# A change to a kernel

A Trainium2 kernel in Tile. Each change is traced through the code before it is run; then its result is given, and at the end why.

## The inputs

From the reference program:

~~~python
D_MODEL = 1024
BATCH = 1
SEQ = 256
DEPTH = 1
HEAD_DIM = 64
HEADS_DIFF = 4
HEADS_MOBA = 8
N_HEADS_TOTAL = HEADS_DIFF + HEADS_MOBA
DIFF_WIDTH = HEADS_DIFF * 2 * HEAD_DIM
MOBA_WIDTH = HEADS_MOBA * HEAD_DIM
MIX_WIDTH = DIFF_WIDTH + MOBA_WIDTH
IN_PROJ_WIDTH = 3 * MIX_WIDTH
DIFF_Q_BLOCK = 128
MOBA_BLOCK = 256
MOBA_TOPK = 3
MOBA_Q_CHUNK = 16
NUM_BUCKETS = 32
MAX_DISTANCE = 2048
N_GROUPS = 4
EXPERTS_PER_GROUP = 8
N_EXPERTS = N_GROUPS * EXPERTS_PER_GROUP
EXPERTS_PER_TOKEN = 2
EXPERT_HIDDEN = 256
DISPATCH_CHUNK = 256
RMS_EPS = 1e-6
NEG_INF = -1e30
kernel_name = 'hybrid_diffattn_moba_hier_moe'
_drawn_inputs = setup_inputs
def setup_inputs(seed: int = 0) -> dict:
    key = jax.random.key(seed)
    ks = jax.random.split(key, 20)
    f32 = jnp.float32
    def nrm(k, shape, scale):
        return jax.random.normal(k, shape, f32) * scale
    def gain(k, shape):
        return 1.0 + 0.05 * jax.random.normal(k, shape, f32)
    return {
        'x': nrm(ks[0], (BATCH, SEQ, D_MODEL), 1.0),
        'norm1_g': gain(ks[1], (DEPTH, D_MODEL)),
        'w_in': nrm(ks[2], (DEPTH, D_MODEL, IN_PROJ_WIDTH), D_MODEL ** -0.5),
        'diff_q_g': gain(ks[3], (DEPTH, HEAD_DIM)),
        'diff_k_g': gain(ks[4], (DEPTH, HEAD_DIM)),
        'lambda_q1': nrm(ks[5], (DEPTH, HEAD_DIM), 0.1),
        'lambda_k1': nrm(ks[6], (DEPTH, HEAD_DIM), 0.1),
        'lambda_q2': nrm(ks[7], (DEPTH, HEAD_DIM), 0.1),
        'lambda_k2': nrm(ks[8], (DEPTH, HEAD_DIM), 0.1),
        'diff_sub_g': gain(ks[9], (DEPTH, 2 * HEAD_DIM)),
        'moba_q_g': gain(ks[10], (DEPTH, HEAD_DIM)),
        'moba_k_g': gain(ks[11], (DEPTH, HEAD_DIM)),
        'rel_bias': nrm(ks[12], (NUM_BUCKETS, N_HEADS_TOTAL), 0.5),
        'w_out': nrm(ks[13], (DEPTH, MIX_WIDTH, D_MODEL), MIX_WIDTH ** -0.5),
        'norm2_g': gain(ks[14], (DEPTH, D_MODEL)),
        'router_group': nrm(ks[15], (DEPTH, D_MODEL, N_GROUPS), D_MODEL ** -0.5),
        'router_expert': nrm(ks[16], (DEPTH, N_GROUPS, D_MODEL, EXPERTS_PER_GROUP), D_MODEL ** -0.5),
        'w_gate': nrm(ks[17], (DEPTH, N_EXPERTS, D_MODEL, EXPERT_HIDDEN), D_MODEL ** -0.5),
        'w_up': nrm(ks[18], (DEPTH, N_EXPERTS, D_MODEL, EXPERT_HIDDEN), D_MODEL ** -0.5),
        'w_down': nrm(ks[19], (DEPTH, N_EXPERTS, EXPERT_HIDDEN, D_MODEL), EXPERT_HIDDEN ** -0.5),
    }
def setup_inputs(seed=0):
    import zlib
    import numpy as np
    out = dict(_drawn_inputs(seed))
    spreads = {}
    factors = {'lambda_q1': 8.0, 'moba_q_g': 3.675, 'moba_k_g': 3.434}
    for name, (base, spread) in spreads.items():
        noise = np.random.default_rng([zlib.crc32(name.encode()), seed]).standard_normal(out[name].shape)
        drawn = base * np.exp(spread * noise) if base else spread * noise
        out[name] = __import__('jax').numpy.asarray(drawn.astype(out[name].dtype))
    for name, factor in factors.items():
        out[name] = (out[name] * factor).astype(out[name].dtype)
    return out
~~~

## The kernel

This version passes the check below. Parts that the changes do not touch are left out, as marked.

~~~python
from contextlib import ExitStack
import numpy as np
import concourse.bass as bass
import concourse.tile as tile
from concourse import mybir
from concourse._compat import with_exitstack
F32 = mybir.dt.float32
F32R = mybir.dt.float32r
BF16 = mybir.dt.bfloat16
I32 = mybir.dt.int32
U32 = mybir.dt.uint32
AF = mybir.ActivationFunctionType
ALU = mybir.AluOpType
AX = mybir.AxisListType
PSUM = bass.MemoryType.PSUM
DRAM = bass.MemoryType.DRAM
P = 128
S = 256
D = 1024
NC = S // P
KC = D // P
HD = 64
E = 32
HID = 256
CAP = 32
EPS = 1e-6
LAMBDA_INIT = 0.8 - 0.6 * float(np.exp(-0.3 * 0))
RING = 16
SPLIT = 4
LATE, LATE2 = 4, 2
SLOTS = RING + LATE + LATE2
CUTS = (0,256,512,768,896,1024)
OVER_E = 28
ROWS_Q = 4
A_COLS = {}
_n = 0
for _name, _w in (("ident", P), ("g1", KC), ("gq", 2), ("gk", 2), ("sub", 1), ("g2", KC), ("g2p", KC),
                  ("iota", E), ("iota1", CAP), ("tri", P), ("router", KC * 40), ("lam", 4 * HD)):
    A_COLS[_name] = (_n, _n + _w)
    _n += _w
A_KEPT, A_LAM = A_COLS["tri"][0], A_COLS["lam"][0]
NB = 384
@with_exitstack
def hybrid_layer_kernel(ctx: ExitStack, tc: tile.TileContext, x, xt, w_in, w_out, w_gate, w_up, w_down, smalls, relb, out):
    nc = tc.nc
    ring = ctx.enter_context(tc.tile_pool(name="ring", bufs=RING))
    per = ctx.enter_context(tc.tile_pool(name="per", bufs=1))
    dram = ctx.enter_context(tc.tile_pool(name="dram", bufs=1, space=DRAM))
    sm = per.tile([P, A_KEPT], F32, name="sm")
    x2 = per.tile([P, NC, D], F32, name="x2")
    rstd = per.tile([P, NC], F32, name="rstd")
    neglam = per.tile([P, 1], F32, name="neglam")
    def col(name, i=None):
        a, b = A_COLS[name]
        return sm[:, a:b] if i is None else sm[:, a + i : a + i + 1]
    ident = col("ident")
# ... lines 57 to 59 left out
    zeros = per.tile([P, P], BF16, name="zeros")
    nc.vector.memset(zeros, 0.0)
    def rows4(w, r0, c0):
        return w[r0 : r0 + 512, c0 : c0 + 512].rearrange("(k p) f -> p k f", p=P)
# ... lines 64 to 67 left out
    for grp in range(2):
        for nh in range(2):
            units.append((rows4(w_out, grp * 512, nh * 512), 4, 1))
    place = {e: [0, 0, 0] for e in range(E)}
    def expert_unit(e, i):
        src = (w_gate, w_up, w_down)[i][e]
        place[e][i] = len(units)
        if i < 2:
            units.append((src.rearrange("(p k) f -> p k f", p=P), KC, 1))
        else:
            units.append((src.rearrange("(k p) f -> p k f", p=P), 2, 1))
    for e in range(E):
        expert_unit(e, 0)
# ... lines 81 to 86 left out
    units[0] = (*units[0][:2], 2)
    tiles = []
    early = {"units": 2}
    used = {"ring": [], "late": [], "late2": []}
    size = {"ring": RING, "late": LATE, "late2": LATE2}
    pools = {"ring": ring}
    LATE_AT = (30, 31, 32, 33)
    def home(j):
        if j >= 16 + SLOTS:
            return home(j - SLOTS)
        if j in LATE_AT:
            return "late"
        return "late2" if j >= 16 + RING + LATE else "ring"
    def fill(i, limit=len(units)):
        while len(tiles) < limit:
            j = len(tiles)
            h = home(j)
            if h not in pools:
                return
            cap = size[h] - (3 if h == "ring" and over_at - RING <= i < over_at else 0)
            if len(used[h]) >= cap and used[h][len(used[h]) - cap] >= i:
                return
            src, k, parts = units[j]
            t = pools[h].tile([P, 2048], F32, name=f"u{j}", tag=h)
            tv = t.rearrange("p (k f) -> p k f", k=k)
            for q in range(parts):
                if j == 0:
                    ks = slice(q * k // parts, (q + 1) * k // parts)
                    nc.sync.dma_start(tv[:, ks], src[:, ks])
                    xt_load(2, 4) if q == 0 else xt_load(4, 8)
                elif j < len(units) - 1:
                    nc.sync.dma_start(tv, src)
                else:
                    for a, b in zip(CUTS, CUTS[1:]):
                        nc.sync.dma_start(tv[:, :, a:b], src[:, :, a:b])
            tiles.append(t)
            used[h].append(j)
    def unit(i, low=None):
        fill(i if low is None else low, max(i + 1, early["units"]))
        return tiles[i]
    def rms_scale(ss, n, width, out_ap, pool):
        v = pool.tile([P, width], F32, name="rv", tag="rv", bufs=2)
        nc.vector.tensor_scalar(v, ss, 1.0 / n, EPS, op0=ALU.mult, op1=ALU.add)
        y0 = pool.tile([P, width], F32, name="ry", tag="ry", bufs=2)
        nc.scalar.activation(y0, v, AF.Ln)
        nc.scalar.activation(y0, y0, AF.Exp, scale=-0.5)
        t = pool.tile([P, width], F32, name="rt", tag="rt", bufs=2)
        nc.vector.tensor_tensor(t, y0, y0, op=ALU.mult)
        nc.vector.tensor_tensor(t, t, v, op=ALU.mult)
        nc.vector.tensor_scalar(t, t, -0.5, 1.5, op0=ALU.mult, op1=ALU.add)
        nc.vector.tensor_tensor(out_ap, y0, t, op=ALU.mult)
    def keep_warm(n, tag):
        if n:
            t = ps.tile([P, 512], F32, name="warm", tag=tag)
        for _ in range(n):
            nc.tensor.matmul(t, zeros, zeros.unsqueeze(1).broadcast_to([P, 4, P]), start=True, stop=True)
    mix = ExitStack()
    work = ExitStack()
    pm = work.enter_context(tc.tile_pool(name="pm", bufs=1, side="right"))
    ps = ctx.enter_context(tc.tile_pool(name="ps", bufs=2, space=PSUM))
    with ExitStack() as att:
        pq = att.enter_context(tc.tile_pool(name="pq", bufs=1))
        tiny = att.enter_context(tc.tile_pool(name="tiny", bufs=4))
        pa = att.enter_context(tc.tile_pool(name="pa", bufs=1))
        pw = att.enter_context(tc.tile_pool(name="pw", bufs=2))
        pd = att.enter_context(tc.tile_pool(name="pd", bufs=1))
        pb = att.enter_context(tc.tile_pool(name="pb", bufs=2))
        xhs = [p.tile([P, KC // 2, S], F32R, name="xh") for p in (pd, pm)]
        xls = [p.tile([P, KC // 2, S], F32R, name="xl") for p in (pd, pm)]
        qT = pq.tile([P, 4, S], F32, name="qT")
        kT = pq.tile([P, 4, S], F32, name="kT")
        rb = pb.tile([33, 12 + NB], F32, name="rb", tag="bias", bufs=3)
        rsb = pb.tile([12, NB], F32, name="rsb", tag="bias", bufs=3)
        rdr = dram.tile([12, NB], F32, name="rdr")
        gks = tiny.tile([P, 2], F32, name="gks", tag="gks", bufs=1)
        gsub = tiny.tile([P, 1], F32, name="gsub", tag="gsub", bufs=1)
        state = {}
        xts = [t.rearrange("p k t -> p (k t)") for t in (qT, kT)]
        def xt_load(a, b):
            half, j = divmod(a, KC // 2)
            nc.sync.dma_start(xts[half][:, j * S : (j + b - a) * S], xt[:, a * S : b * S])
        def x_split(k):
            half, j = divmod(k, KC // 2)
            src = xts[half][:, j * S : (j + 1) * S]
            h = xhs[half][:, j, :]
            nc.scalar.activation(h, src, AF.Copy, scale=col("g1", k))
            nc.vector.scalar_tensor_tensor(xls[half][:, j, :], src, col("g1", k), h.bitcast(F32),
                                           op0=ALU.mult, op1=ALU.subtract)
        def x_norm():
            for c in range(NC):
                sq = pa.tile([P, D], F32, name="sq", tag="vt")
                ss = tiny.tile([P, 1], F32, name="ss", tag="ss")
                nc.scalar.activation(sq, x2[:, c, :], AF.Square, accum_out=ss)
                rms_scale(ss, D, 1, rstd[:, c : c + 1], tiny)
        def scalars():
            lsc = tiny.tile([P, HD], F32, name="lsc", tag="lsc", bufs=1)
            ls = tiny.tile([P, 2], F32, name="ls", tag="ls", bufs=1)
            for i in range(2):
                a = i * 2 * HD
                nc.vector.tensor_tensor(lsc, lam[:, a : a + HD], lam[:, a + HD : a + 2 * HD], op=ALU.mult)
                nc.vector.tensor_reduce(ls[:, i : i + 1], lsc, axis=AX.X, op=ALU.add)
            nc.scalar.activation(ls, ls, AF.Exp)
            nc.vector.scalar_tensor_tensor(neglam, ls[:, 1:2], -LAMBDA_INIT, ls[:, 0:1], op0=ALU.add, op1=ALU.subtract)
            nc.vector.scalar_tensor_tensor(gks, col("gq"), HD**-0.5, col("gk"), op0=ALU.mult, op1=ALU.mult)
            nc.vector.tensor_scalar(gsub, col("sub"), 1.0 - LAMBDA_INIT, None, op0=ALU.mult)
        def bias_table():
            pb = ps.tile([P, 512], F32, name="pb", tag="tr")
            nc.tensor.matmul(pb[:12, :NB], rb[:, :12], rb[:, 12:], start=True, stop=True)
            nc.vector.tensor_copy(rsb, pb[:12, :NB])
            nc.sync.dma_start(rdr, rsb)
        def bias_loads():
            state["bias"] = [bias_tile(h0, nc.sync) for h0 in (0, 2, 4)]
        def bias_tile(h0, eng):
            t = pb.tile([P, 2, 256], F32, name="bias", tag="bias", bufs=3)
            src = bass.AP(tensor=rdr.tensor, offset=rdr.offset + h0 * NB, ap=[[1, P], [NB, 2], [1, 256]])
            eng.dma_start(t, src)
            return t
        def stage(u, k):
            raw = unit(u)[:, k * 512 : (k + 1) * 512]
            hi = pm.tile([P, 512], F32R, name="hi", tag="hi", bufs=SPLIT)
            lo = pm.tile([P, 512], F32R, name="lo", tag="lo", bufs=SPLIT)
            nc.scalar.activation(hi, raw, AF.Copy)
            (nc.gpsimd if u * 4 + k in (0,3,) else nc.vector).tensor_tensor(lo, raw, hi.bitcast(F32), op=ALU.subtract)
            return hi, lo
        def product_calls(hls, c, k0, first, last, pp, cols=slice(0, 512)):
            pp = pp[:, : cols.stop - cols.start]
            for kk, (hi, lo) in enumerate(hls):
                half, k = divmod(k0 + kk, KC // 2)
                ah = xhs[half][:, k, c * P : (c + 1) * P]
                al = xls[half][:, k, c * P : (c + 1) * P]
                for i, (a, w) in enumerate(((ah, hi), (al, hi), (ah, lo))):
                    yield lambda a=a, w=w, kk=kk, i=i: nc.tensor.matmul(
                        pp, a, w[:, cols], start=first and kk == 0 and i == 0, stop=last and kk == len(hls) - 1 and i == 2)
        def products(*args):
            for call in product_calls(*args):
                state["mm"] = call()
        def new_pp():
            return [ps.tile([P, 512], F32, name="pp", tag="pp") for _ in range(NC)]
        def post_qk(pps, g):
            ss = tiny.tile([P, NC, 8], F32, name="ssq", tag="ssq")
            raws = []
            for c in range(NC):
                raw = pb.tile([P, 8, HD], F32, name="qk", tag="qk", bufs=2)
# ... lines 230 to 234 left out
            for c in range(NC):
                sq = ps.tile([P, 512], F32, name="sq", tag="lg")
                nc.scalar.activation(sq, raws[c].rearrange("p h d -> p (h d)"), AF.Square)
                nc.vector.tensor_reduce(ss[:, c, :], sq.rearrange("p (h d) -> p h d", h=8), axis=AX.X, op=ALU.add)
            r = tiny.tile([P, NC, 8], F32, name="rq", tag="rq")
# ... lines 240 to 243 left out
        def heads_transposed(raws, dst, gscale):
            for c in range(NC):
                pt = ps.tile([P, 512], F32, name="pt", tag="tr")
                flat = raws[c].rearrange("p h d -> p (h d)")
                for j in range(4):
                    nc.tensor.transpose(pt[:, j * P : (j + 1) * P], flat[:, j * P : (j + 1) * P], ident)
                nc.scalar.activation(
                    dst[:, :, c * P : (c + 1) * P], pt.rearrange("p (j t) -> p j t", j=4), AF.Copy,
                    scale=1.0 if gscale is None else gscale)
        def post_v(pps):
            state["vt"] = dst = pa.tile([P, NC, 512], F32, name="vt", tag="vt")
            for c in range(NC):
                nc.scalar.activation(dst[:, c, :], pps[c], AF.Copy, scale=rstd[:, c : c + 1])
        def backward(ap):
            (ps_, pn), (_, n_) = ap.ap
            return bass.AP(tensor=ap.tensor, offset=ap.offset + n_ - 1, ap=[[ps_, pn], [-1, n_]])
        def step_a(g, hp):
            bt = state["bias"][hp // 2 if g == 0 else 2 + hp]
            lgs = [ps.tile([P, 512], F32, name="lg", tag="lg") for _ in range(2)]
            n = pw.tile([P, 2, 384], F32, name="n", tag="n", bufs=2)
# ... lines 264 to 270 left out
            for c in range(NC):
                nk = (c + 1) * P
                cs = slice(c * P, c * P + nk)
                mn = tiny.tile([P, 2], F32, name="mn", tag="mn")
                s = tiny.tile([P, 2], F32, name="s", tag="s")
# ... lines 276 to 281 left out
                rr = tiny.tile([P, 2], F32, name="rr", tag="rr")
# ... lines 283 to 286 left out
                else:
                    nc.vector.tensor_copy(state["rinv"][:, c, hp : hp + 1], rr[:, 0:1])
                    f = tiny.tile([P, 1], F32, name="f", tag="f")
                    nc.vector.scalar_tensor_tensor(f, s[:, 0:1], neglam, rr[:, 1:2], op0=ALU.mult, op1=ALU.mult)
                    nc.vector.scalar_tensor_tensor(n[:, 0, cs], n[:, 1, cs], f, n[:, 0, cs], op0=ALU.mult, op1=ALU.add)
        def step_b(g, hp):
            for m in range(1 if g == 0 else 2):
                pt = ps.tile([P, 512], F32, name="pt", tag="tr")
                for i in range(3):
                    nc.tensor.transpose(pt[:, i * P : (i + 1) * P], state[("n", g, hp)][:, m, i * P : (i + 1) * P], ident)
                w = pw.tile([P, 384], F32, name="wT", tag="wT", bufs=4)
                if m == 0:
                    nc.scalar.activation(w, pt[:, :384], AF.Copy)
                else:
                    nc.vector.tensor_copy(w, pt[:, :384])
                state[("wT", g, hp, m)] = w
        def step_c(g, hp):
# ... lines 304 to 310 left out
            at = ps.tile([P, 512], F32, name="at", tag="av")
# ... lines 312 to 321 left out
        def begin():
            state["av"] = [ps.tile([P, 512], F32, name="av", tag="av") for _ in range(NC)]
            state["rinv"] = tiny.tile([P, NC, 4], F32, name="rinv", tag="rinv")
        def finish():
            r = state["rinv"]
            r2 = tiny.tile([P, NC, 4], F32, name="r2", tag="r2")
            ss = tiny.tile([P, NC, 4], F32, name="ssa", tag="ssa")
            yt = pa.tile([P, NC, 512], F32, name="y", tag="vt")
# ... lines 330 to 336 left out
                nc.vector.tensor_reduce(ss[:, c, :], state["av"][c].rearrange("p (h d) -> p h d", h=4), axis=AX.X, op=ALU.add)
# ... lines 338 to 341 left out
        def transposed():
            for c in range(NC):
                flat = state["y"][c].rearrange("p h d -> p (h d)")
                pt = ps.tile([P, 512], F32, name="pt", tag="tr")
                for j in range(4):
                    nc.tensor.transpose(pt[:, j * P : (j + 1) * P], flat[:, j * P : (j + 1) * P], ident)
                pv = pt.rearrange("p (j t) -> p j t", j=4)
                h = xhs[0][:, :, c * P : (c + 1) * P]
                l = xls[0][:, :, c * P : (c + 1) * P]
                nc.scalar.activation(h, pv, AF.Copy, scale=gsub)
                nc.vector.scalar_tensor_tensor(l, pv, gsub, h.bitcast(F32), op0=ALU.mult, op1=ALU.subtract)
# ... lines 353 to 361 left out
        lam = pw.tile([P, 2, 384], F32, name="n", tag="n", bufs=2).rearrange("p m t -> p (m t)")[:, : 4 * HD]
        nc.sync.dma_start(lam, smalls[:, A_LAM : A_LAM + 4 * HD])
        def all_units():
            early["units"] = len(units)
        def attention(g, hp):
            return lambda: step_a(g, hp), lambda: step_b(g, hp), lambda: step_c(g, hp)
        (a0, b0, c0), (a1, b1, c1), (a2, b2, c2), (a3, b3, c3) = [attention(0, hp) for hp in range(4)]
        (d0, e0, f0), (d1, e1, f1), (d2, e2, f2), (d3, e3, f3) = [attention(1, hp) for hp in range(4)]
        def more_bias():
            state["bias"].append(bias_tile(2 * len(state["bias"]), nc.gpsimd))
# ... lines 372 to 379 left out
        def staged(i):
            for j in range(2 * i + SPLIT - 2, 2 * i + SPLIT):
                if j < 64:
                    ahead.append(stage(j // 4, j % 4))
            return [ahead.pop(0) for _ in range(2)]
# ... lines 385 to 410 left out
        for nh in range(2):
# ... lines 412 to 421 left out
    pools["late"] = ctx.enter_context(tc.tile_pool(name="late", bufs=LATE, reuse_waits="tile"))
    xq = ctx.enter_context(tc.tile_pool(name="xq", bufs=1, reuse_waits="tile"))
    x2q = xq.tile([P, NC, KC, P], F32, name="x2q")
    rt = ctx.enter_context(tc.tile_pool(name="rt", bufs=1, reuse_waits="tile"))
    ss2 = rt.tile([P, NC, 3], F32, name="ss2")
    xr = mix.enter_context(tc.tile_pool(name="xr", bufs=1, reuse_waits="tile"))
    tr = xr.tile([P, A_LAM - A_KEPT], F32, name="tr")
    nc.gpsimd.dma_start(tr, smalls[:, A_KEPT:A_LAM])
    tri = xr.tile([P, P], BF16, name="tri")
# ... lines 431 to 434 left out
    pls = [ps.tile([P, 512], F32, name="pl", tag="lg") for _ in range(NC)]
    sel = [{} for _ in range(NC)]
    def small(name, w, dt=F32, pool=None, tag=None, bufs=2):
        return (pool or rt).tile([P, w], dt, name=name, tag=tag or name, bufs=bufs)
    def added(c, n0, n, pp):
        for h in range(0, n, 256):
            dst = x2[:, c, n0 + h : n0 + h + 256]
            nc.vector.tensor_tensor(dst, dst, pp[:, h : h + 256], op=ALU.add)
            a = (n0 + h) // KC
            nc.gpsimd.tensor_copy(x2q[:, c, :, a : a + 256 // KC], dst.rearrange("t (p k) -> t k p", k=KC))
    def turned(c, n0, n, m):
        calls, xTs = [], []
        for h in range(n // m):
            pt = ps.tile([P, 512], F32, name="pt", tag="tr")[:, :m]
            src = x2[:, c, n0 + h * m : n0 + (h + 1) * m]
            dst = xr.tile([P, 2, P], F32, name="xT", tag="xT", bufs=3)
            def call(j, src=src, pt=pt, dst=dst, h=h):
                r = nc.tensor.transpose(pt[:, j * P : (j + 1) * P], src[:, j * P : (j + 1) * P], ident)
                if j == m // P - 1:
                    flat = dst.rearrange("p j t -> p (j t)")[:, :m]
                    if h == 1:
                        nc.vector.tensor_copy(flat, pt)
                    else:
                        nc.scalar.activation(flat, pt, AF.Copy)
                return r
# ... lines 460 to 463 left out
    def routed(c, n0, xTs):
        for j, (xT, i) in enumerate(xTs):
            k = n0 // P + j
            yield lambda k=k, xT=xT, i=i: nc.tensor.matmul(
                pls[c][:, :40], xT[:, i, :], rw[:, k, :], start=k == 0, stop=k == KC - 1)
    def squared(c, n0, n, pp, part):
        nc.scalar.activation(pp[:, :n], x2[:, c, n0 : n0 + n], AF.Square, accum_out=ss2[:, c, part : part + 1])
    def in_order(*calls):
        for call in calls:
            with tc.issue_after(state["mm"].ins):
                state["mm"] = call()
    def select(c):
        pl, d = pls[c], sel[c]
        gm, gi, pen = small("gm", 8), small("gi", 8, U32, xr), small("pen", 4, F32, xr)
        Lm, em, ei = small("Lm", E, F32, None, "t32", 3), small("em", 8), small("ei", 8, U32, xr)
        oh, mb = small("oh", 2 * E, BF16).rearrange("p (i e) -> p i e", i=2), small("mb", E, F32, None, "t32", 3)
        nc.vector.max(gm, pl[:, 32:40])
        nc.vector.max_index(gi, gm, pl[:, 32:40])
        nc.vector.tensor_tensor(pen, gi[:, 0:1].broadcast_to([P, 4]), col("iota")[:, 0:4], op=ALU.not_equal)
        nc.vector.scalar_tensor_tensor(
            Lm.rearrange("p (g e) -> p g e", g=4), pen.unsqueeze(2).broadcast_to([P, 4, 8]), -1.0e30,
            pl[:, 0:32].rearrange("p (g e) -> p g e", g=4), op0=ALU.mult, op1=ALU.add)
        nc.vector.max(em, Lm)
        nc.vector.max_index(ei, em, Lm)
        nc.vector.tensor_tensor(oh, ei[:, 0:2].unsqueeze(2).broadcast_to([P, 2, E]),
                                col("iota").unsqueeze(1).broadcast_to([P, 2, E]), op=ALU.is_equal)
        d["oh"] = oh
        prk = pl[:, 64 : 64 + E]
        in_order(*[lambda c2=c2, i=i: nc.tensor.matmul(
            prk, tri if c2 == c else ones, sel[c2]["oh"][:, i, :], start=c2 == 0 and i == 0, stop=c2 == c and i == 1)
            for c2 in range(c + 1) for i in range(2)])
        nc.vector.tensor_tensor(mb, oh[:, 0, :], oh[:, 1, :], op=ALU.add)
        nc.vector.scalar_tensor_tensor(R1[:, c, :], prk, 1.0, mb, op0=ALU.add, op1=ALU.mult)
        d.update(gm=gm, em=em)
    def token_scale(c):
        sst = small("sst", 1)
        nc.vector.tensor_tensor(sst, ss2[:, c, 0:1], ss2[:, c, 1:2], op=ALU.add)
        if c == 1:
            nc.vector.tensor_tensor(sst, sst, ss2[:, c, 2:3], op=ALU.add)
        rms_scale(sst, D, 1, rstd[:, c : c + 1], rt)
    def weights(c):
        r2, d = rstd[:, c : c + 1], sel[c]
        gm, em, oh = d["gm"], d["em"], d["oh"]
        ngm, gs, ge, ee, w1, w2 = (small(n, w, F32, ew) for n, w in (
            ("ngm", 2), ("gs", 1), ("ge", 4), ("ee", 1), ("w1", 1), ("w2", 1)))
        wa = small("wa", E, F32, None, "t32", 3)
        nc.vector.scalar_tensor_tensor(ngm[:, 0:1], gm[:, 0:1], -1.0, r2, op0=ALU.mult, op1=ALU.mult)
        nc.vector.scalar_tensor_tensor(ngm[:, 1:2], em[:, 0:1], -1.0, r2, op0=ALU.mult, op1=ALU.mult)
        nc.scalar.activation(ge, pls[c][:, 32:36], AF.Exp, bias=ngm[:, 0:1], scale=r2, accum_out=gs)
        nc.scalar.activation(ee, em[:, 1:2], AF.Exp, bias=ngm[:, 1:2], scale=r2)
        nc.vector.tensor_scalar(w1, ee, 1.0, gs, op0=ALU.add, op1=ALU.mult)
        nc.vector.reciprocal(w1, w1)
        nc.vector.tensor_tensor(w2, w1, ee, op=ALU.mult)
        nc.vector.tensor_scalar(wa, oh[:, 1, :], w2, None, op0=ALU.mult)
        nc.vector.scalar_tensor_tensor(W[:, c, :], oh[:, 0, :], w1, wa, op0=ALU.mult, op1=ALU.add)
    u = 16
    G = 4
    x2p = x2.rearrange("t c (p k) -> t c k p", k=KC)
    g2p = A_COLS["g2p"][0]
    def places(g, c):
        p = ew.tile([P, G, CAP], F32, name="Pm", tag="Pm", bufs=2)
        r = R1[:, c, g * G : (g + 1) * G].unsqueeze(2).broadcast_to([P, G, CAP])
        it = col("iota1").unsqueeze(1).broadcast_to([P, G, CAP])
        nc.vector.tensor_tensor(p, r, it, op=ALU.is_equal)
        ps_ = ew.tile([P, G * CAP], F32, name="Ps", tag="Ps", bufs=2)
        state["ps"] = nc.vector.tensor_scalar(ps_, p.rearrange("p g s -> p (g s)"), rstd[:, c : c + 1], None, op0=ALU.mult)
        return p, ps_
    def gathered(st, q4, pg, a, b):
        state["xe"] = nc.vector.tensor_tensor(
            st["xe"][:, q4 * 4 : q4 * 4 + 4, a:b], pg.rearrange("p (j t) -> p j t", j=4)[:, :, a:b],
            sm[:, g2p + q4 * 4 : g2p + q4 * 4 + 4].unsqueeze(2).broadcast_to([P, 4, b - a]), op=ALU.mult)
    def prep(g):
        st = {"g": g}
        st["P"] = [places(g, c) for c in range(NC)]
        st["xe"] = ew.tile([P, KC, G * CAP], F32, name="xe", tag="xe", bufs=1)
        for q4 in range(2):
            pg = ps.tile([P, 512], F32, name="pg", tag="tr")
            for j in range(4):
                for c in range(NC):
                    pe(nc.tensor.matmul(pg[:, j * P : (j + 1) * P], x2q[:, c, q4 * 4 + j, :], st["P"][c][1],
                                        start=c == 0, stop=c == NC - 1))
            gathered(st, q4, pg, 0, P)
        return st
    def weighted(st):
        g = st["g"]
        pt = ps.tile([P, 512], F32, name="ptr", tag="tr")
        for c in range(NC):
            q = st["P"][c][1].rearrange("p (g s) -> p g s", g=G)
            nc.vector.tensor_tensor(q, st["P"][c][0],
                                    W[:, c, g * G : (g + 1) * G].unsqueeze(2).broadcast_to([P, G, CAP]), op=ALU.mult)
            pe(nc.tensor.transpose(pt[:, c * P : (c + 1) * P], q.rearrange("p g s -> p (g s)"), ident))
        if g < E // G - 1:
            st["pT"] = ex.tile([P, S], F32, name="pT", tag="pT")
            st["o"] = ex.tile([P, D], F32, name="oG", tag="oG")
        else:
            t = pools["late"].tile([P, 2048], F32, name="oL", tag="late")
            st["o"], st["pT"] = t[:, :D], t[:, D : D + S]
        nc.scalar.activation(st["pT"], pt[:, :S], AF.Copy)
    def pe(call):
        state["mm"] = tc.keep_in_program_order(call)
    def half(e, st, i, low):
        j0 = (e % G) * CAP
        t = unit(place[e][i], low)
        wv = t.rearrange("p (k f) -> p k f", k=KC)
        pg = ps.tile([P, 512], F32, name="pgu", tag="pp")
        for r in range(KC // ROWS_Q):
            for q in range(ROWS_Q):
                k = q * (KC // ROWS_Q) + r
                pe(nc.tensor.matmul(pg[q * CAP : (q + 1) * CAP, :HID], st["xe"][:, k, j0 : j0 + CAP], wv[:, k, :],
                                    start=r == 0, stop=r == KC // ROWS_Q - 1, tile_position=(0, q * CAP)))
        return t, pg
    def gate(e, st):
        t, pg = half(e, st, 0, place[e - 1][0] if e else None)
        st["parts"] = t
        nc.scalar.activation(t[:, :HID], pg[:, :HID], AF.Copy)
        return t
    def up(e, st, t):
        _, pg = half(e, st, 1, place[e][0])
        nc.vector.tensor_copy(t[:, HID : 2 * HID], pg[:, :HID])
    def folded(t):
        pt = ps.tile([P, 512], F32, name="ptr", tag="tr")
        for j in range(4):
            pe(nc.tensor.transpose(pt[:, j * P : (j + 1) * P], t[:, j * P : (j + 1) * P], ident))
        parts = pt.rearrange("p (j q s) -> p j s q", j=4, q=ROWS_Q)
        gu = ew.tile([P, 4, CAP], F32, name="gu", tag="gu", bufs=1)
        nc.vector.tensor_reduce(gu[:, :2], parts[:, :2], axis=AX.X, op=ALU.add)
        nc.scalar.activation(gu[:, :2], gu[:, :2], AF.Silu)
        nc.vector.tensor_reduce(gu[:, 2:], parts[:, 2:], axis=AX.X, op=ALU.add)
        hT = ew.tile([P, 2, CAP], F32, name="hT", tag="hT", bufs=2)
        nc.vector.tensor_tensor(hT, gu[:, :2], gu[:, 2:], op=ALU.mult)
        return hT
    def warmed(n, tag):
        t = ps.tile([P, 512], F32, name="warm", tag=tag)
        for _ in range(n):
            pe(nc.tensor.matmul(t, zeros, zeros.unsqueeze(1).broadcast_to([P, 4, P]), start=True, stop=True))
    def down(e, st, hT, low):
        j0 = (e % G) * CAP
        dv = unit(place[e][2], low).rearrange("p (c n) -> p c n", c=2)
        pd = ps.tile([P, 512], F32, name="pd", tag="tr")
        for c in range(2):
            for j in range(4):
                pe(nc.tensor.matmul(pd[j * 32 : (j + 1) * 32, :256], hT[:, c, :], dv[:, c, j * 256 : (j + 1) * 256],
                                    start=c == 0, stop=c == 1, tile_position=(0, j * 32)))
        for j in range(4):
            dst = st["o"][j0 : j0 + CAP, j * 256 : (j + 1) * 256]
            if j % 2 == 0:
                nc.scalar.activation(dst, pd[j * 32 : (j + 1) * 32, :256], AF.Copy)
            else:
                nc.vector.tensor_copy(dst, pd[j * 32 : (j + 1) * 32, :256])
    y = []
    def combined(st, c, nh):
        pe(nc.tensor.matmul(y[c][nh], st["pT"][:, c * P : (c + 1) * P], st["o"][:, nh * 512 : (nh + 1) * 512],
                            start=st["g"] == 0, stop=st["g"] == E // G - 2))
        if st["g"] == E // G - 2:
            dst = x2[:, c, nh * 512 : (nh + 1) * 512]
            nc.vector.tensor_tensor(dst, dst, y[c][nh], op=ALU.add)
    def combine(st):
        if not y:
            y.extend([ps.tile([P, 512], F32, name="y", tag=t) for t in ("lg", "av")] for _ in range(NC))
        for c in range(NC):
            for nh in range(2):
                combined(st, c, nh)
    def last(e, st, hT):
        j0 = (e % G) * CAP
        dv = unit(place[e][2]).rearrange("p (c n) -> p c n", c=2)
        def first(j):
            pd = ps.tile([P, 512], F32, name="pd", tag="pp")
            a, b = CUTS[j], CUTS[j + 1]
            for c in range(2):
                pe(nc.tensor.matmul(pd[j0 : j0 + CAP, : b - a], hT[:, c, :], dv[:, c, a:b],
                                    start=c == 0, stop=c == 1, tile_position=(0, j0)))
            nc.scalar.activation(st["o"][j0 : j0 + CAP, a:b], pd[j0 : j0 + CAP, : b - a], AF.Copy)
        first(0)
        for j in range(len(CUTS) - 1):
            if j < len(CUTS) - 2:
                first(j + 1)
            cs = slice(CUTS[j], CUTS[j + 1])
            w = CUTS[j + 1] - CUTS[j]
            for c in range(NC):
                py = ps.tile([P, 512], F32, name="py", tag="lg" if c == 0 else "av")
                pe(nc.tensor.matmul(py[:, :w], st["pT"][:, c * P : (c + 1) * P], st["o"][:, cs], start=True, stop=True))
                nc.vector.tensor_tensor(x2[:, c, cs], x2[:, c, cs], py[:, :w], op=ALU.add)
            nc.sync.dma_start(out[:, cs].rearrange("(c p) n -> p c n", p=P), x2[:, :, cs])
    def overflow():
        rv = nc.values_load(flag[0:1, 0:1], min_val=0, max_val=S)
        used["ring"] += [over_at - 1] * 3
        with tc.If(rv > CAP):
            tA = ring.tile([P, 2048], F32, name="tA", tag="ring")
            tW = ring.tile([P, 2048], F32, name="tW", tag="ring")
            tH = ring.tile([P, 2048], F32, name="tH", tag="ring")
            xT = tA.rearrange("p (k t) -> p k t", k=KC)
            xn = tW.rearrange("p (c k t) -> p c k t", c=NC, k=KC)
            for c in range(NC):
                nc.scalar.activation(xn[:, c], x2p[:, c], AF.Copy, scale=rstd[:, c : c + 1])
                for q4 in range(2):
                    pt = ps.tile([P, 512], F32, name="ptr", tag="tr")
                    for j in range(4):
                        nc.tensor.transpose(pt[:, j * P : (j + 1) * P], xn[:, c, q4 * 4 + j, :], ident)
                    nc.vector.tensor_tensor(
                        xT[:, q4 * 4 : q4 * 4 + 4, c * P : (c + 1) * P], pt.rearrange("p (j t) -> p j t", j=4),
                        sm[:, g2p + q4 * 4 : g2p + q4 * 4 + 4].unsqueeze(2).broadcast_to([P, 4, P]), op=ALU.mult)
            hv = tH[:, 0:512].rearrange("p (c t) -> p c t", c=2)
            sv = tH[:, 512:1024].rearrange("p (c t) -> p c t", c=2)
            wo = tH[:, 1024 : 1024 + NC * E].rearrange("p (c e) -> p c e", c=NC)
            wc = tH[:, 1152 : 1152 + NC]
            for c in range(NC):
                nc.vector.scalar_tensor_tensor(wo[:, c, :], R1[:, c, :], CAP + 0.5, W[:, c, :], op0=ALU.is_gt, op1=ALU.mult)
            with tc.For_i(0, E, 1) as ie:
                for i, wsrc in enumerate((w_gate, w_up)):
                    nc.sync.dma_start(tW.rearrange("p (k f) -> p k f", k=KC),
                                      wsrc[bass.ds(ie, 1)].rearrange("a (p k) f -> p (a k) f", p=P))
                    wv = tW.rearrange("p (k f) -> p k f", k=KC)
                    for c in range(2):
                        ph = ps.tile([P, 512], F32, name="ph", tag="pp")
                        for k in range(KC):
                            nc.tensor.matmul(ph[:, :S], wv[:, k, c * P : (c + 1) * P], xT[:, k, :], start=k == 0, stop=k == KC - 1)
                        if i == 0:
                            nc.scalar.activation(sv[:, c, :], ph[:, :S], AF.Silu)
                        else:
                            nc.vector.tensor_tensor(hv[:, c, :], sv[:, c, :], ph[:, :S], op=ALU.mult)
                nc.sync.dma_start(tW.rearrange("p (c n) -> p c n", c=2),
                                  w_down[bass.ds(ie, 1)].rearrange("a (c p) n -> p (a c) n", p=P))
                wv = tW.rearrange("p (c n) -> p c n", c=2)
                for c in range(NC):
                    nc.vector.tensor_copy(wc[:, c : c + 1], wo[:, c, bass.ds(ie, 1)])
                    for nh in range(2):
                        py = ps.tile([P, 512], F32, name="py", tag="tr")
                        for kc in range(2):
                            nc.tensor.matmul(py, hv[:, kc, c * P : (c + 1) * P], wv[:, kc, nh * 512 : (nh + 1) * 512],
                                             start=kc == 0, stop=kc == 1)
                        dst = x2[:, c, nh * 512 : (nh + 1) * 512]
                        nc.vector.scalar_tensor_tensor(dst, py, wc[:, c : c + 1], dst, op0=ALU.mult, op1=ALU.add)
    st = {"g": 0, "P": []}
    for nh, c in ((0, 1), (0, 0), (1, 0)):
        if (nh, c) != (0, 0):
            hls = [h for b in range(2) for h in staged(28 + nh * 2 + b)]
        pp = ps.tile([P, 512], F32, name="pp", tag="pp")
        products(hls, c, 4, True, True, pp)
        added(c, nh * 512, 512, pp)
        turn, xTs = turned(c, nh * 512, 512, 256)
        if nh == 0:
            for call in turn:
                call()
            squared(c, 0, 512, pp, 0)
            for call in routed(c, 0, xTs):
                call()
    ppa, ppb, *pgs = [ps.tile([P, 512], F32, name="pp", tag=t) for t in ("pp", "av", "av", "pp")]
    pa_, pb_ = [list(product_calls(hls, 1, 4, True, True, t, slice(n, n + 256))) for n, t in ((0, ppa), (256, ppb))]
    in_order(*pa_[:6], *turn[:2], *pa_[6:9], *turn[2:], *pa_[9:])
    added(1, 512, 256, ppa)
    squared(0, 512, 512, pp, 1)
    r0 = list(routed(0, 512, xTs))
    turna, xTa = turned(1, 512, 256, 256)
# ... lines 717 to 719 left out
    ew = ctx.enter_context(tc.tile_pool(name="ew", bufs=2, side="right", reuse_waits="tile"))
    ones = ew.tile([P, P], BF16, name="ones", bufs=1)
    nc.gpsimd.memset(ones, 1.0)
    W = ew.tile([P, NC, E], F32, name="W", bufs=1)
    R1 = ew.tile([P, NC, E], F32, name="R1", bufs=1)
    flag = ew.tile([P, 1], I32, name="flag", bufs=1)
    pools["late2"] = ctx.enter_context(tc.tile_pool(name="late2", bufs=LATE2, side="right", reuse_waits="tile"))
    fill(u)
    turnb, xTb = turned(1, 768, 256, 256)
    zrhs = zeros.unsqueeze(1).broadcast_to([P, 4, P])
    opened = [lambda t=t: nc.tensor.matmul(t, zeros, zrhs, start=True, stop=False) for t in pgs]
    in_order(opened[0], *routed(1, 512, xTa), *turnb, opened[1])
    squared(1, 512, 256, ppa, 1)
    select(0)
    in_order(*routed(1, 768, xTb))
    squared(1, 768, 256, ppb, 2)
    for c in range(NC):
        if c == 1:
            select(1)
        token_scale(c)
        st["P"].append(places(0, c))
        if c == 1:
            mix.close()
            ex = ctx.enter_context(tc.tile_pool(name="ex", bufs=1, reuse_waits="tile"))
            st["xe"] = ew.tile([P, KC, G * CAP], F32, name="xe", tag="xe", bufs=1)
        calls = [lambda k=k, c=c: nc.tensor.matmul(
            pgs[k // 4][:, k % 4 * P : k % 4 * P + P], x2q[:, c, k, :], st["P"][c][1],
            start=False, stop=c == 1 and k % 4 == 3) for k in range(KC)]
        if c == 0:
            in_order(*calls[:4])
            held = calls[4:]
        else:
            in_order(*held, *calls)
    for a, b in ((0, CAP), (CAP, G * CAP)):
        for q4 in range(2):
            gathered(st, q4, pgs[q4], a, b)
    t = gate(0, st)
    up(0, st, t)
    with tc.issue_after(state["ps"].ins):
        for c in range(NC):
            weights(c)
    pc = pls[1][:, 128 : 128 + E]
    for c in range(NC):
        for i in range(2):
            pe(nc.tensor.matmul(pc, ones, sel[c]["oh"][:, i, :], start=c == 0 and i == 0, stop=c == NC - 1 and i == 1))
    cm = small("cm", 1)
    with tc.issue_after(state["ps"].ins):
        nc.vector.tensor_reduce(cm, pc, axis=AX.X, op=ALU.max)
        nc.vector.tensor_copy(flag, cm)
    before, queue = None, []
    for e in range(1, E):
        g, i = divmod(e, G)
# ... lines 772 to 774 left out
        t = gate(e, st)
        queue.append((e - 1, old, folded(old_t)))
        if i == 2 and g > 0:
            combine(before)
        up(e, st, t)
        if i == G - 1 and g < E // G - 1:
            nxt = prep(g + 1)
        if i == 2:
            weighted(st)
        if e == E - 1:
            warmed(2, "lg")
        if e > 1:
            down(*queue.pop(0), place[e][0])
        if e == OVER_E:
            overflow()
    hT = folded(t)
    down(*queue.pop(0), place[E - 1][0])
    warmed(2, "lg")
    last(E - 1, st, hT)
_OUTS = [((1, 256, 1024), "float32")]
def _bucket_onehot():
    i = np.arange(NB)
    dist = i - 127
    n = np.maximum(dist, 0)
    nf = np.maximum(n, 1).astype(np.float64)
    large = 16 + (np.log(nf / 16) / np.log(2048 / 16) * 16 + 1e-9).astype(np.int64)
    b = np.where(n < 16, n, np.minimum(large, 31))
    oh = np.zeros((33, NB), np.float32)
    oh[b, i] = 1.0
    oh[:, dist < 0] = 0.0
    oh[32, dist < 0] = 1.0
    return oh
def _layout(inputs):
    a = {k: np.asarray(v) for k, v in inputs.items()}
    def pk(v):
        return v.reshape(KC, P).T
    def two(v):
        return np.concatenate([v, v])
    def rows(v):
        return np.broadcast_to(v[None, :], (P, v.shape[0]))
    idx = np.arange(P)
    parts = {
# ... lines 817 to 838 left out
def kernel(**inputs):
# ... lines 840 to 843 left out
    for name, a in _layout(inputs).items():
        a = np.ascontiguousarray(a)
        arrays[f"in_{name}_dram"] = a
        args.append(nc.dram_tensor(f"in_{name}_dram", a.shape, mybir.dt.from_np(a.dtype), kind="ExternalInput").ap())
    outs = []
    for i, (shape, dtype) in enumerate(_OUTS):
        outs.append(nc.dram_tensor(f"out_{i}_dram", shape, mybir.dt.from_np(np.dtype(dtype)), kind="ExternalOutput").ap())
# ... lines 851 to 855 left out
~~~

## The check

Each version is built for the chip and then run in the instruction-level simulator with its race detector on. The run must end, and the outputs must be finite and agree with the reference within bounds. A version can fail by a data race, a semaphore race, a deadlock, NaN or inf, wrong values, a read of memory that it has not written, or a refusal by the build. The simulator fills memory that was never written with NaN and refuses most reads of bytes that still belong to an earlier tile. Tile gives a tile its slot at its first write; tiles of one tag take their slots in the order in which the code first writes them, while other ready work may be reordered; a deadlock over slots is found when the kernel is built. The race detector takes semaphore waits and drains, with what follows from them, as order. Queue order serves between TensorE's matmuls and transposes, except in the row-tile case below; on another engine it does not order a compute instruction's write after an earlier compute instruction's read, whatever the distance. It also counts as data races, when nothing orders them, two engines on one PSUM bank and 32-partition quadrant, reads included; two matmuls from different row tiles of one tiling mode into one bank and quadrant; and two Pool instructions in which different Q7 cores both read or both write the same 16 partitions, the cores being counted from each operand's start partition. A wait on an engine's compute instruction covers its earlier compute instructions. Most reads of SBUF or PSUM bytes last written under another tensor's name are refused, padding included.

## Change 1, to the kernel above

~~~diff
--- before.py
+++ after.py
@@ -28,8 +28,9 @@
 RING = 16
 SPLIT = 4
 LATE, LATE2 = 4, 2
-SLOTS = RING + LATE + LATE2
-CUTS = (0,256,512,768,896,1024)
+SLOTS = RING + LATE + LATE2 + 1
+LATE3_AT = 16 + SLOTS - 1
+CUTS = ((0, 0, 1024), (1, 0, 512), (1, 512, 1024))
 OVER_E = 28
 ROWS_Q = 4
 A_COLS = {}
@@ -87,8 +88,8 @@
     units[0] = (*units[0][:2], 2)
     tiles = []
     early = {"units": 2}
-    used = {"ring": [], "late": [], "late2": []}
-    size = {"ring": RING, "late": LATE, "late2": LATE2}
+    used = {"ring": [], "late": [], "late2": [], "x2": []}
+    size = {"ring": RING, "late": LATE, "late2": LATE2, "x2": 1}
     pools = {"ring": ring}
     LATE_AT = (30, 31, 32, 33)
     def home(j):
@@ -96,6 +97,8 @@
             return home(j - SLOTS)
         if j in LATE_AT:
             return "late"
+        if j == LATE3_AT:
+            return "x2"
         return "late2" if j >= 16 + RING + LATE else "ring"
     def fill(i, limit=len(units)):
         while len(tiles) < limit:
@@ -107,7 +110,7 @@
             if len(used[h]) >= cap and used[h][len(used[h]) - cap] >= i:
                 return
             src, k, parts = units[j]
-            t = pools[h].tile([P, 2048], F32, name=f"u{j}", tag=h)
+            t = pools[h].tile([P, 2048], F32, name=f"u{j}", tag=h) if h != "x2" else pools[h]
             tv = t.rearrange("p (k f) -> p k f", k=k)
             for q in range(parts):
                 if j == 0:
@@ -117,8 +120,8 @@
                 elif j < len(units) - 1:
                     nc.sync.dma_start(tv, src)
                 else:
-                    for a, b in zip(CUTS, CUTS[1:]):
-                        nc.sync.dma_start(tv[:, :, a:b], src[:, :, a:b])
+                    for c, a, b in CUTS:
+                        nc.sync.dma_start(tv[:, c, a:b], src[:, c, a:b])
             tiles.append(t)
             used[h].append(j)
     def unit(i, low=None):
@@ -518,7 +521,8 @@
         nc.vector.scalar_tensor_tensor(W[:, c, :], oh[:, 0, :], w1, wa, op0=ALU.mult, op1=ALU.add)
     u = 16
     G = 4
-    x2p = x2.rearrange("t c (p k) -> t c k p", k=KC)
+    x2n = x2q.rearrange("t c k p -> t c p k")
+    CROSS = [(j, c) for c in range(NC) for j in range(4)]
     g2p = A_COLS["g2p"][0]
     def places(g, c):
         p = ew.tile([P, G, CAP], F32, name="Pm", tag="Pm", bufs=2)
@@ -544,20 +548,30 @@
                                         start=c == 0, stop=c == NC - 1))
             gathered(st, q4, pg, 0, P)
         return st
+    def weighted_last(st):
+        t = pools["late"].tile([P, 2048], F32, name="oL", tag="late")
+        st["o"], st["pT"] = t[:, :D].rearrange("p (i n) -> p i n", i=G), t[:, D:].rearrange("p (i t) -> p i t", i=G)
+        for i in range(G):
+            pt = ps.tile([P, 512], F32, name="ptr", tag="tr")
+            for c in range(NC):
+                q = st["P"][c][1].rearrange("p (j s) -> p j s", j=G)
+                e = st["g"] * G + i
+                nc.vector.tensor_scalar(q, st["P"][c][0][:, i : i + 1, :].broadcast_to([P, G, CAP]),
+                                        W[:, c, e : e + 1], None, op0=ALU.mult)
+                pe(nc.tensor.transpose(pt[:, c * P : (c + 1) * P], q.rearrange("p j s -> p (j s)"), ident))
+            nc.scalar.activation(st["pT"][:, i, :], pt[:, :S], AF.Copy)
     def weighted(st):
         g = st["g"]
+        if g == E // G - 1:
+            return weighted_last(st)
         pt = ps.tile([P, 512], F32, name="ptr", tag="tr")
         for c in range(NC):
             q = st["P"][c][1].rearrange("p (g s) -> p g s", g=G)
             nc.vector.tensor_tensor(q, st["P"][c][0],
                                     W[:, c, g * G : (g + 1) * G].unsqueeze(2).broadcast_to([P, G, CAP]), op=ALU.mult)
             pe(nc.tensor.transpose(pt[:, c * P : (c + 1) * P], q.rearrange("p g s -> p (g s)"), ident))
-        if g < E // G - 1:
-            st["pT"] = ex.tile([P, S], F32, name="pT", tag="pT")
-            st["o"] = ex.tile([P, D], F32, name="oG", tag="oG")
-        else:
-            t = pools["late"].tile([P, 2048], F32, name="oL", tag="late")
-            st["o"], st["pT"] = t[:, :D], t[:, D : D + S]
+        st["pT"] = ex.tile([P, S], F32, name="pT", tag="pT")
+        st["o"] = ex.tile([P, D], F32, name="oG", tag="oG")
         nc.scalar.activation(st["pT"], pt[:, :S], AF.Copy)
     def pe(call):
         state["mm"] = tc.keep_in_program_order(call)
@@ -596,54 +610,63 @@
         t = ps.tile([P, 512], F32, name="warm", tag=tag)
         for _ in range(n):
             pe(nc.tensor.matmul(t, zeros, zeros.unsqueeze(1).broadcast_to([P, 4, P]), start=True, stop=True))
+    def down_product(hT, dv, pd, cs, js):
+        for c in cs:
+            for j in js:
+                pe(nc.tensor.matmul(pd[j * 32 : (j + 1) * 32, :256], hT[:, c, :], dv[:, c, j * 256 : (j + 1) * 256],
+                                    start=c == 0, stop=c == 1, tile_position=(0, j * 32)))
     def down(e, st, hT, low):
-        j0 = (e % G) * CAP
+        i = e % G
         dv = unit(place[e][2], low).rearrange("p (c n) -> p c n", c=2)
         pd = ps.tile([P, 512], F32, name="pd", tag="tr")
-        for c in range(2):
-            for j in range(4):
-                pe(nc.tensor.matmul(pd[j * 32 : (j + 1) * 32, :256], hT[:, c, :], dv[:, c, j * 256 : (j + 1) * 256],
-                                    start=c == 0, stop=c == 1, tile_position=(0, j * 32)))
+        down_product(hT, dv, pd, range(2), range(4))
+        if st["g"] == E // G - 1:
+            moved(st, i, pd, slice(0, P))
+            return
         for j in range(4):
-            dst = st["o"][j0 : j0 + CAP, j * 256 : (j + 1) * 256]
+            dst = st["o"][i * CAP : (i + 1) * CAP, j * 256 : (j + 1) * 256]
             if j % 2 == 0:
                 nc.scalar.activation(dst, pd[j * 32 : (j + 1) * 32, :256], AF.Copy)
             else:
                 nc.vector.tensor_copy(dst, pd[j * 32 : (j + 1) * 32, :256])
+    def moved(st, i, pd, rows):
+        nc.scalar.activation(st["o"][rows, i, :P], pd[rows, :P], AF.Copy)
+        nc.vector.tensor_copy(st["o"][rows, i, P:], pd[rows, P:256])
+    def spread(st, i, pairs):
+        for j, c in pairs:
+            r = slice(j * CAP, (j + 1) * CAP)
+            pe(nc.tensor.matmul(y[j][:, c * 256 : c * 256 + 256], st["pT"][r, i, c * P : (c + 1) * P],
+                                st["o"][r, i, :], start=False, stop=i == G - 1 and c == NC - 1, tile_position=(j * CAP, 0)))
     y = []
-    def combined(st, c, nh):
-        pe(nc.tensor.matmul(y[c][nh], st["pT"][:, c * P : (c + 1) * P], st["o"][:, nh * 512 : (nh + 1) * 512],
-                            start=st["g"] == 0, stop=st["g"] == E // G - 2))
-        if st["g"] == E // G - 2:
-            dst = x2[:, c, nh * 512 : (nh + 1) * 512]
-            nc.vector.tensor_tensor(dst, dst, y[c][nh], op=ALU.add)
     def combine(st):
         if not y:
-            y.extend([ps.tile([P, 512], F32, name="y", tag=t) for t in ("lg", "av")] for _ in range(NC))
+            y.extend(ps.tile([P, 512], F32, name="y", tag=t) for t in ("lg", "lg", "av", "av"))
         for c in range(NC):
-            for nh in range(2):
-                combined(st, c, nh)
-    def last(e, st, hT):
-        j0 = (e % G) * CAP
+            for j in range(4):
+                pe(nc.tensor.matmul(y[j][:, c * 256 : c * 256 + 256], st["pT"][:, c * P : (c + 1) * P],
+                                    st["o"][:, j * 256 : (j + 1) * 256], start=st["g"] == 0 and c == 0, stop=False))
+    def residual(c, res):
+        for j in range(4):
+            pe(nc.tensor.matmul(y[j][:, c * 256 : c * 256 + 256], ident, res[:, c, j * 256 : (j + 1) * 256],
+                                start=False, stop=False))
+    def last(e, st, hT, res):
         dv = unit(place[e][2]).rearrange("p (c n) -> p c n", c=2)
-        def first(j):
-            pd = ps.tile([P, 512], F32, name="pd", tag="pp")
-            a, b = CUTS[j], CUTS[j + 1]
-            for c in range(2):
-                pe(nc.tensor.matmul(pd[j0 : j0 + CAP, : b - a], hT[:, c, :], dv[:, c, a:b],
-                                    start=c == 0, stop=c == 1, tile_position=(0, j0)))
-            nc.scalar.activation(st["o"][j0 : j0 + CAP, a:b], pd[j0 : j0 + CAP, : b - a], AF.Copy)
-        first(0)
-        for j in range(len(CUTS) - 1):
-            if j < len(CUTS) - 2:
-                first(j + 1)
-            cs = slice(CUTS[j], CUTS[j + 1])
-            w = CUTS[j + 1] - CUTS[j]
-            for c in range(NC):
-                py = ps.tile([P, 512], F32, name="py", tag="lg" if c == 0 else "av")
-                pe(nc.tensor.matmul(py[:, :w], st["pT"][:, c * P : (c + 1) * P], st["o"][:, cs], start=True, stop=True))
-                nc.vector.tensor_tensor(x2[:, c, cs], x2[:, c, cs], py[:, :w], op=ALU.add)
-            nc.sync.dma_start(out[:, cs].rearrange("(c p) n -> p c n", p=P), x2[:, :, cs])
+        pd = ps.tile([P, 512], F32, name="pd", tag="tr")
+        down_product(hT, dv, pd, (0,), range(4))
+        warmed(2, "pp")
+        for nh in range(2):
+            down_product(hT, dv, pd, (1,), (2 * nh, 2 * nh + 1))
+            moved(st, G - 1, pd, slice(nh * 64, nh * 64 + 64))
+            j0 = 2 * nh
+            spread(st, G - 1, [(j, c) for c in range(NC) for j in (j0, j0 + 1)])
+            for c, eng in enumerate((nc.scalar, nc.sync)):
+                for j in (j0, j0 + 1):
+                    dst = res[:, c, j * 256 : (j + 1) * 256]
+                    if j == j0:
+                        nc.scalar.activation(dst, y[j][:, c * 256 : c * 256 + 256], AF.Copy)
+                    else:
+                        nc.vector.tensor_copy(dst, y[j][:, c * 256 : c * 256 + 256])
+                eng.dma_start(out[c * P : (c + 1) * P, nh * 512 : nh * 512 + 512], res[:, c, nh * 512 : nh * 512 + 512])
     def overflow():
         rv = nc.values_load(flag[0:1, 0:1], min_val=0, max_val=S)
         used["ring"] += [over_at - 1] * 3
@@ -654,7 +677,7 @@
             xT = tA.rearrange("p (k t) -> p k t", k=KC)
             xn = tW.rearrange("p (c k t) -> p c k t", c=NC, k=KC)
             for c in range(NC):
-                nc.scalar.activation(xn[:, c], x2p[:, c], AF.Copy, scale=rstd[:, c : c + 1])
+                nc.scalar.activation(xn[:, c], x2q[:, c], AF.Copy, scale=rstd[:, c : c + 1])
                 for q4 in range(2):
                     pt = ps.tile([P, 512], F32, name="ptr", tag="tr")
                     for j in range(4):
@@ -691,8 +714,8 @@
                         for kc in range(2):
                             nc.tensor.matmul(py, hv[:, kc, c * P : (c + 1) * P], wv[:, kc, nh * 512 : (nh + 1) * 512],
                                              start=kc == 0, stop=kc == 1)
-                        dst = x2[:, c, nh * 512 : (nh + 1) * 512]
-                        nc.vector.scalar_tensor_tensor(dst, py, wc[:, c : c + 1], dst, op0=ALU.mult, op1=ALU.add)
+                        dst = x2n[:, c, nh * 64 : (nh + 1) * 64, :]
+                        nc.vector.scalar_tensor_tensor(dst, py.rearrange("t (p k) -> t p k", k=KC), wc[:, c : c + 1], dst, op0=ALU.mult, op1=ALU.add)
     st = {"g": 0, "P": []}
     for nh, c in ((0, 1), (0, 0), (1, 0)):
         if (nh, c) != (0, 0):
@@ -733,6 +756,8 @@
     select(0)
     in_order(*routed(1, 768, xTb))
     squared(1, 768, 256, ppb, 2)
+    pools["x2"] = x2.rearrange("p c n -> p (c n)")
+    fill(u)
     for c in range(NC):
         if c == 1:
             select(1)
@@ -782,15 +807,25 @@
         if i == 2:
             weighted(st)
         if e == E - 1:
-            warmed(2, "lg")
+            hT = folded(t)
         if e > 1:
             down(*queue.pop(0), place[e][0])
         if e == OVER_E:
             overflow()
-    hT = folded(t)
+        if e == E - 1:
+            rt_ = ring.tile([P, 2048], F32, name="res", tag="ring")
+            res = rt_.rearrange("p (c n) -> p c n", c=NC)
+            for c in range(NC):
+                for nh in range(2):
+                    nc.gpsimd.tensor_copy(res[:, c, nh * 512 : (nh + 1) * 512].rearrange("t (p k) -> t p k", k=KC),
+                                          x2n[:, c, nh * 64 : (nh + 1) * 64, :])
+    spread(st, 0, CROSS)
+    spread(st, 1, CROSS)
     down(*queue.pop(0), place[E - 1][0])
-    warmed(2, "lg")
-    last(E - 1, st, hT)
+    residual(0, res)
+    residual(1, res)
+    spread(st, 2, CROSS)
+    last(E - 1, st, hT, res)
 _OUTS = [((1, 256, 1024), "float32")]
 def _bucket_onehot():
     i = np.arange(NB)
~~~

### Trace

1. Hunks.
- Constants: `SLOTS` = 23, `LATE3_AT` = 38, `CUTS` becomes (c, a, b) triples.
- `used`/`size`/`home`/`fill`: new home "x2" of size 1; the persistent tile `x2` holds weight units; the last unit loads in three pieces.
- `x2p` is replaced by `x2n`, a view of `x2q`; `CROSS` lists (j, c) pairs.
- `weighted_last`: `o` [P,4,256] and `pT` [P,4,256] in one "late" tile; four "tr" PSUM tiles.
- `down_product`, `down`, `moved`: for group 7, `pd` is copied by ScalarE (columns 0:128) and VectorE (columns 128:256).
- `spread`, `combine`, `residual`: four `y` banks (lg, lg, av, av), row-tiled matmuls.
- `last`: "tr" `pd`, `warmed(2, "pp")`, copies from `y` into `res`, output DMAs.
- `overflow` reads and updates `x2q`.
- `pools["x2"]` is set, then `fill(u)`.
- Main loop: `folded(t)` moves up, `res` is a ring tile filled by Pool, and the tail is reordered.

2. The x2 home. Units number 16 + 96 = 112. `home` gives "x2" for 38, 61, 84 and 107. For j = 36, 37 it gives "late2"; "late" gets 30 to 33; 16 to 29, 34 and 35 are the 16 ring units. One period is 16 + 4 + 2 + 1 = 23, which matches `SLOTS`. The last unit, 111, maps 88, 65, 42, 19: ring.

3. Is `x2` still read after the first DMA into it is traced? The last printed readers are `squared(1, 768, 256, ppb, 2)`, the `turnb` transposes and the `gpsimd.tensor_copy` in `added`. All are traced before `pools["x2"] = ...`. After that, `prep`, `overflow` and `res` use `x2q`/`x2n`, and the old adds into `x2` in `combined` and `last` are gone. Tile orders the DMA after those reads from the tile's access history. For reuse, `used[h][len(used[h]) - cap] >= i` holds unit 61 back until `low` passes 38. The unit order and `over_at` (lines 81 to 86) are left out, as are lines 717 to 719 and 772 to 774.

4. `gate` writes `t[:, :HID]` into the weight tile itself. When that tile is `x2`, the write is under the name `x2`, and `folded` reads it there. For e, `gate(e)` calls `fill` with low `place[e - 1][0]`, so the tile of e-1 is held until `folded(old_t)` is traced; `up` raises low only after that line. This suspicion closes on `low`.

5. Overflow layout. `x2q[t,c,k,p]` = `x2[t,c,p*8+k]`, equal to the old `x2p`. `x2n[:, c, nh*64:(nh+1)*64, :]` is [t,64,8] with column (nh*64+p)*8+k = nh*512 + p*8 + k, matching the rearranged `py`. The last `prep(7)` runs at e = 27, before `OVER_E` = 28, so the gathers see the unmodified `x2q`. The `res` copy at e = 31 inverts the same layout.

6. `weighted_last` at e = 30. `q[t,j,s]` = `Pm[t,i,s]` × `W[t,c,28+i]` for every j, so the transpose puts the slot weights in all four quadrants. `q` is rewritten per i, after the previous transpose's read, which Tile tracks across engines. The pointer scalar is fp32 [P,1] in SBUF. `pT[:, i, :]` is 256 wide, and 4 × 256 fills `t[:, D:]`. `down(28)` is popped at e = 30, after `weighted(st)`, so `o` exists.

7. Accumulation bits in `y[j]`. `combine` for g = 0 has `start=True` only at c = 0, the first matmul in each bank. The Trainium skill, PSUM — Partial Sum Buffer, states that this clears the bits over the bank and the quadrants written, so c = 1 on columns 256:512 overwrites and later matmuls add. `combine(before)` runs at e = 6, 10, …, 30 for groups 0 to 6. `pls` ("lg") and `pgs[0]` ("av") are last read before e = 1, so the four slots free up; `warmed` moved to "pp", leaving "lg" alone.

8. `moved`: is it two engines in one bank and quadrant? ScalarE reads `pd[0:128, 0:128]` and VectorE reads `pd[0:128, 128:256]`. Tile's bank tracker serializes a same-bank pair of two engines within one tensor, and `pd` is one tensor. The same holds for the copies in `last`, where each `y[j]` has a single reading engine anyway, and for c = 1 matmuls into `pd` rows 64:128. Closed.

9. `spread` shapes. `pT[r, i, c*P:(c+1)*P]` is [32,128], `o[r, i, :]` is [32,256], and both start at partition 32j, matching `tile_position=(j * CAP, 0)`. Row quadrant j of `pd` holds output columns j*256 onwards, so `y[j]` gets the right block. Values agree.

10. Row tiles within the spreads: bank `y[j]` is written only by row tile 32j, for all i and c. Tiles (0,0), (32,0), (64,0), (96,0) go to four live PSUM tiles, which never share a bank. No two row tiles of the 32-row mode meet in one bank.

11. Neighbours across modes. `combine` and `residual` write `y[j]` as full 128-row matmuls from row 0; `spread` writes it from row 32j with 32 rows. The sequence is combine(6), spread 0, spread 1, `down(30)`, residual 0, residual 1, spread 2. `residual(1)` ends with j = 1, 2, 3, and `spread(st, 2, CROSS)` follows at once with j = 0, 1, 2, 3. The check counts a conflict for different row tiles of one tiling mode; these pairs are of two modes. It also says queue order serves except across row tiles. Are the pairs ordered otherwise? Spread 2 waits on `moved(st, 2)`, which waits only on `down(30)`, earlier than the residuals. That wait covers spreads 0 and 1, but it binds spread 2, not the residual matmuls. So spread 1 → residual and residual → spread 2 rest on queue order alone. The Trainium skill, TensorE: Matmul & The Clock Gate, states that matmuls start and end in program order. The 128-row matmul occupies every row group, which puts these pairs outside the one-mode rule as written.

12. Slots and legality. `res` is one extra ring tile not entered in `used`. At e = 31 the late ring units are few and older slots are released once their readers finish; its writers depend on `x2q`, a free slot and, since tiles of one tag take their slots in the order of first writes, the ring tiles first written before it. Unit 111 is traced by `fill` either earlier or later, and its slot needs only readers traced before. "tr" order at e = 31: folded(30), folded(31), pd(29), pd(30), pd(31), each released by readers independent of later ones. `hT` has bufs 2, yet at e = 31 three are live: hT(29) still queued, hT(30) from `folded(old_t)`, and hT(31) from the moved `folded(t)`.

13. Following that count. hT(31) is written on VectorE and needs hT(29)'s slot, freed by the `down(29)` matmuls. Those are kept in program order after the transposes of folded(31), which need only a "tr" slot. `pd(29)` needs the slot of folded(30)'s `pt`, freed by its reduces, which need `gu` (bufs 1) freed by hT(29)'s write, long done. So `down(29)` runs, then hT(31) is written. Tile assigns slots at first write and reorders other ready work, so the VectorE copy in `moved` is not stuck. No cycle.

14. Output. `res` is read by `residual` before the copies overwrite it, tracked across engines. The DMAs cover both c and both nh; the Pool copies read and write partitions 0 to 127 alike.

15. Weighing. No certain fault appears. The riskiest access is `spread(st, 2, CROSS)` into `y[j]` directly after `residual(1, res)`; `y.extend(... ("lg", "lg", "av", "av"))` keeps each 32-row tile in its own bank, and the remaining pairs cross modes. A data race there is the possible failure, the three live `hT` tiles second. The forecast is a pass.

Verdict before the run: it passes the check (chance of passing: 62 in 100).

### Result

The version passed the check. It also gave the right result on a Trainium2 chip.

## Why change 1 passed

A near version failed with a data race:

~~~text
PsumBankConflict: PSUM bank conflict (core 0): PE WRITE(y_2050) and the earlier PE WRITE(y_2050) both use PSUM bank 7, partitions 0-31, and nothing orders them: the earlier instruction is PE instruction #1670 and engine PE is only synchronized with PE instructions through #1657. PSUM collision: two Tensor Engine matmuls from different row tiles (stationary operands at SBUF partitions 0 and 32, tiling mode 32x128) write the same PSUM bank quadrant (partitions 0-127 and 0-127) without ordering. The PE array runs different row tiles of one tiling mode concurrently; on trn2 this is NRT error 1004 (PSUM_COLLISION) at 4 or more fp32 columns per matmul and silently wrong sums at 1-2 columns.
[cut]
~~~

From that version to this one (the hunks that bear on the fault; one other is left out):

~~~diff
--- before.py
+++ after.py
@@ -523,5 +523,5 @@
     G = 4
     x2n = x2q.rearrange("t c k p -> t c p k")
-    CROSS = ((0, 0), (2, 0), (1, 1), (3, 1), (1, 0), (3, 0), (0, 1), (2, 1))
+    CROSS = [(j, c) for c in range(NC) for j in range(4)]
     g2p = A_COLS["g2p"][0]
     def places(g, c):
@@ -636,19 +636,18 @@
         for j, c in pairs:
             r = slice(j * CAP, (j + 1) * CAP)
-            pe(nc.tensor.matmul(y[c][j // 2][:, j % 2 * 256 : j % 2 * 256 + 256], st["pT"][r, i, c * P : (c + 1) * P],
-                                st["o"][r, i, :], start=False, stop=i == G - 1, tile_position=(j * CAP, 0)))
+            pe(nc.tensor.matmul(y[j][:, c * 256 : c * 256 + 256], st["pT"][r, i, c * P : (c + 1) * P],
+                                st["o"][r, i, :], start=False, stop=i == G - 1 and c == NC - 1, tile_position=(j * CAP, 0)))
     y = []
-    def combined(st, c, nh):
-        pe(nc.tensor.matmul(y[c][nh], st["pT"][:, c * P : (c + 1) * P], st["o"][:, nh * 512 : (nh + 1) * 512],
-                            start=st["g"] == 0, stop=False))
     def combine(st):
         if not y:
-            y.extend([ps.tile([P, 512], F32, name="y", tag=t) for t in ("lg", "av")] for _ in range(NC))
+            y.extend(ps.tile([P, 512], F32, name="y", tag=t) for t in ("lg", "lg", "av", "av"))
         for c in range(NC):
-            for nh in range(2):
-                combined(st, c, nh)
+            for j in range(4):
+                pe(nc.tensor.matmul(y[j][:, c * 256 : c * 256 + 256], st["pT"][:, c * P : (c + 1) * P],
+                                    st["o"][:, j * 256 : (j + 1) * 256], start=st["g"] == 0 and c == 0, stop=False))
     def residual(c, res):
-        for nh in range(2):
-            pe(nc.tensor.matmul(y[c][nh], ident, res[:, c, nh * 512 : (nh + 1) * 512], start=False, stop=False))
+        for j in range(4):
+            pe(nc.tensor.matmul(y[j][:, c * 256 : c * 256 + 256], ident, res[:, c, j * 256 : (j + 1) * 256],
+                                start=False, stop=False))
     def last(e, st, hT, res):
         dv = unit(place[e][2]).rearrange("p (c n) -> p c n", c=2)
~~~

The riskiest new code is `spread`, whose matmuls use 32-row stationary operands at `tile_position=(j * CAP, 0)` and each write all 128 PSUM partitions. The message states the rule: the PE array runs different row tiles of one tiling mode concurrently, so two of them may not write one bank and quadrant unordered. The Trainium skill, PSUM — Partial Sum Buffer, agrees: different row tiles cannot use one bank at the same time, and software must synchronize them. `pe` gives program order only.

The near version wrote `y[c][j // 2][:, j % 2 * 256 : j % 2 * 256 + 256]`. For one c, j = 0 and j = 1 shared a bank. That fits the message: `y_2050`, bank 7, stationary operands at partitions 0 and 32, mode 32x128. The pair is likely `(0, 0)` with `(1, 0)` or `(1, 1)` with `(0, 1)`. The interleaved `CROSS` only spaced them apart in the queue.

The passing version indexes by row tile, `y[j][:, c * 256 : c * 256 + 256]`, over four tiles from `("lg", "lg", "av", "av")`. Each bank then sees one 32-row tile only. With both c in one bank, `start=st["g"] == 0 and c == 0` keeps the second half from clearing the first half's bits.

The trace in hindsight. Step 10 decided it: each 32-row tile writes only its own `y[j]` bank, the sharing the near version failed on. The result settles, for this check, step 11's doubt about 128-row `residual` matmuls next to 32-row `spread` matmuls, and the three live `hT` tiles of steps 12 and 13, since a slot deadlock would have stopped the build. The chip run gave the right result. Steps 2, 3, 4 and 12 rested on left-out lines: the unit count and order, and where `old_t` and `st` are set.

To carry over. When a change adds matmuls whose `tile_position` row differs, list for each PSUM bank which row tiles write it. Two row tiles of one tiling mode that write one bank and quadrant must be kept apart, for example by separate PSUM tiles, or ordered by a real wait or an explicit drain; disjoint columns and queue spacing do not order them.
